# A change to a kernel

A Trainium2 kernel in raw Bass. Each change is traced through the code before it is run; then its result is given, and at the end why.

## The inputs

From the reference program:

~~~python
D_MODEL = 1024
BATCH = 1
SEQ = 256
DEPTH = 2
GRID_W = 64
CTX_LEN = 256
HEAD_DIM = 64
MLA_HEADS = D_MODEL // (2 * HEAD_DIM)
MLA_Q_RANK = 3 * D_MODEL // 8
MLA_KV_RANK = D_MODEL // 4
MLA_NOPE = HEAD_DIM
MLA_ROPE = HEAD_DIM // 2
MLA_QK = MLA_NOPE + MLA_ROPE
MLA_V = HEAD_DIM
NA_HEADS = D_MODEL // (2 * HEAD_DIM)
NA_WIN_ROWS = 8
NA_WIN_COLS = 16
D_IN = MLA_Q_RANK + MLA_KV_RANK + MLA_ROPE + 3 * NA_HEADS * HEAD_DIM
ROPE_THETA = 10000.0
Q_BLOCK = 128
CONV_WIDTH = 31
PEER_HEADS = 8
PEER_N_KEYS = 128
PEER_N_EXPERTS = PEER_N_KEYS * PEER_N_KEYS
PEER_TOPK = 16
PEER_KEY_DIM = 256
PEER_TOKEN_BLOCK = 128
EPS = 1e-6
CHUNK = 64
RMS_EPS = 1e-6
D_FF = 2816
DA_HEADS = 4
DA_HEAD_DIM = 64
DA_V_DIM = 2 * DA_HEAD_DIM
DA_WIDTH = DA_HEADS * DA_V_DIM
ML_HEADS = 4
ML_QK_DIM = 64
ML_V_DIM = 128
ML_WIDTH = ML_HEADS * ML_V_DIM
ML_CONV = 4
ML_QK_COLS = 2 * ML_HEADS * ML_QK_DIM
MIX_WIDTH = DA_WIDTH + ML_WIDTH
SPLIT_IDX = tuple(int(s) for s in np.cumsum(COLS)[:-1])
def setup_inputs(seed=0):
    out = dict(first_inputs(seed))
    for name, value in second_inputs(seed + 1).items():
        if name != "x":
            out[name + "_2"] = value
    return out
def setup_inputs(seed=0):
    import zlib
    import numpy as np
    out = dict(_drawn_inputs(seed))
    spreads = {}
    factors = {'g_norm1': 2.741,
     'mla_g_qa': 8.0,
     'mla_g_kva': 4.627,
     'mla_g_q': 8.0,
     'mla_g_k': 8.0,
     'na_g_q': 8.0,
     'na_g_k': 8.0,
     'na_rpb': 6.724,
     'conv_b_pw1': 18.234,
     'conv_b_ln': 8.297,
     'ml_conv_b_2': 7.95,
     'g_norm2': 3.027,
     'conv_b_dw': 8.0,
     'conv_g_ln': 2.979,
     'conv_b_pw2': 3.104}
    for name, (base, spread) in spreads.items():
        noise = np.random.default_rng([zlib.crc32(name.encode()), seed]).standard_normal(out[name].shape)
        drawn = base * np.exp(spread * noise) if base else spread * noise
        out[name] = jnp.asarray(drawn.astype(out[name].dtype))
    for name, factor in factors.items():
        out[name] = (out[name] * factor).astype(out[name].dtype)
    return out
~~~

## The kernel

This version passes the check below. Parts that the changes do not touch are left out, as marked.

~~~python
# ... lines 1 to 3 stand in the diff
import numpy as np
import concourse.bass as bass
from concourse import mybir
F32 = mybir.dt.float32
F32R = mybir.dt.float32r
U32 = mybir.dt.uint32
ALU = mybir.AluOpType
ACT = mybir.ActivationFunctionType
AX_X = mybir.AxisListType.X
P = 128
D = 1024
KC = D // P
T = 256
TB = T // P
S2 = 2 * T
GRID_W = 64
H = 8
NOPE, ROPE = 64, 32
QK = NOPE + ROPE
WIN_COLS, WIN_ROWS = 16, 8
TAPS = 31
NKEY = 128
# ... lines 26 to 42 left out
ADA_BANKS = [0, 1, 2, 3]
ADA_EARLY = 2
PICKS = H * TB * TOPK
SPAN = 4
GROUPS = PICKS // SPAN
PER_HEAD = GROUPS // H
# ... lines 49 to 54 stand in the diff
ADA_PARTS = [(0, 0, 4), (0, 4, 12), (1, 0, 4), (1, 4, 12)]
COL_GROUPS = 4
COL_WIDTH = P // COL_GROUPS
COLS_FIRST = 144
ALL_BANKS = [4, 5, 6, 7, 0, 1, 2, 3]
AHEAD = 4
SOFTMAX_AHEAD = AHEAD - 1
def columns():
    at, out = 0, {}
    sizes = [("c", 8), ("c_ctx", 8), ("b_ada", LAYERS * 48), ("g_norm1", LAYERS * 8), ("g_norm2", LAYERS * 8),
             ("g_qa", 3), ("g_kva", 2), ("g_q", 1), ("g_k", 1), ("na_g_q", 1), ("na_g_k", 1),
             ("b_pw1", 16), ("w_dw", 8 * TAPS), ("b_dw", 8), ("g_ln", 8), ("b_ln", 8), ("b_pw2", 8),
# ... lines 67 to 72 left out
COL, NCOL = columns()
def constants():
    at, out = 0, {}
    for name, n in [("ident", P), ("ones", P), ("zeros", P), ("pair", P), ("iota", P), ("rot_da", P),
# ... lines 77 to 133 left out
    def product(self, tile=None):
        return self.products(1, 1, [tile])[0]
# ... lines 136 to 156 left out
def make_plan():
    plan = Plan()
# ... lines 159 to 162 left out
        before, plan.bank_set = plan.bank_set, banks
        rows = plan.products(len(tiles) // 4, 1, tiles[3::4])
        plan.bank_set = [turn_bank]
        out["ada", part] = tiles, rows, plan.product(tiles[-1])
        plan.bank_set = before
# ... lines 168 to 172 left out
    a["norm"] = [plan.product() for _ in range(2)]
# ... lines 174 to 187 left out
    a["qup"] = [plan.product() for _ in range(3)] + [plan.product(a["t_qup"][2])]
    a["t_kvup"] = plan.tiles(2)
    a["kup"] = [plan.product() for _ in range(8)]
    a["vm"] = [plan.product() for _ in range(3)] + [plan.product(a["t_kvup"][1])]
# ... lines 192 to 194 left out
    a["hn"][0] = [plan.product() for _ in range(counts[0])]
    a["hn"][1] = [plan.product() for _ in range(counts[1])]
    a["rope_q"] = [plan.product() for _ in range(4)]
    a["hn"][2] = [plan.product() for _ in range(counts[2])]
    a["hn"][3] = [plan.product() for _ in range(counts[3])]
    a["rope_k"] = [plan.product() for _ in range(4)]
    a["hn"][4] = [plan.product() for _ in range(counts[4])]
    a["order"] = attention_order(32, 4)
    plan.bank_set = ALL_BANKS
    for step in a["order"]:
        a[step] = plan.product()
    plan.bank_set = STREAM_BANKS
# ... lines 207 to 210 left out
    def peer(l):
# ... lines 212 to 220 left out
        a["query"], a["keys"] = [None] * H, [None] * H
        plan.bank_set = PEER_BANKS
        def query(h):
            a["query"][h] = [plan.product(t) for t in a["t_query"][2 * h:2 * h + 2]]
        def keys(h):
            a["keys"][h] = plan.product()
        query(0)
        a["rows"] = [plan.product() for _ in range(4)]
        keys(0)
        for h in range(1, LEAD):
            query(h)
        for h in range(1, LEAD):
            keys(h)
        for n in range(GROUPS):
            h = n // PER_HEAD + LEAD
            if n % PER_HEAD == SPAN and h < H:
                query(h)
                keys(h)
        a["back"] = [plan.product() for _ in range(4)]
        plan.bank_set = STREAM_BANKS
        out["peer", l] = a
        out["end", ("peer", l)] = plan.index
    peer(0)
    a = {"norm": plan.product()}
# ... lines 245 to 250 stand in the diff
    a["pw2"] = [plan.product(t) for t in a["t_pw2"]]
    out["conv"] = a
    out["end", ("conv", 0)] = plan.index
    peer(1)
    def ffn(f):
        a = {"norm": plan.product()}
# ... lines 257 to 263 left out
    for l in range(LAYERS):
# ... lines 265 to 269 left out
        a["gate"] = plan.product(a["t_gate"])
        a["t_vd"] = plan.tiles(4)
        a["t_vl"] = plan.tiles(4)
        a["rope"] = [plan.product() for _ in range(4)]
        a["order"] = attention_order(2 * DA_H, 2)
        plan.bank_set = ALL_BANKS
# ... lines 276 to 282 left out
        plan.bank_set = STREAM_BANKS
        a["sub"] = [plan.product() for _ in range(4)]
# ... lines 285 to 290 left out
def bass_two_blocks(nc, stream, x_cols, ctx_cols, cols_in, const_in, tab_attn, tab_mix, rpb_windows, keys_in,
                    experts_u, experts_v, out):
    plan, PL = make_plan()
    exp_scale_m = QK ** -0.5
    exp_scale_n = NOPE ** -0.5
    with ExitStack() as ctx:
        def sb(name, shape, dt=F32):
            return ctx.enter_context(nc.sbuf_tensor(name, shape, dt))
        def sem(name):
            return ctx.enter_context(nc.semaphore(name))
# ... lines 301 to 310 left out
        cols = sb("cols", [P, NCOL])
# ... lines 312 to 324 left out
        def bank(pr):
            return ps[:, pr.bank, :]
        def col(name, k=0, n=1, rows=slice(0, P)):
            return cols[rows, COL[name][0] + k:COL[name][0] + k + n]
        def const(name, rows=slice(0, P), a=0, b=None):
            first, n = CON[name]
            return con[rows, first + a:first + (n if b is None else b)]
        def carve(sizes):
            at, got = 0, {}
            for name, n in sizes:
                got[name] = arena[:, at:at + n]
                at += n
            assert at <= T * NKEY, at
            return got
        A = carve([("a2", KC * S2), ("ctx", KC * T), ("cq", 3 * T), ("ckv", 2 * S2), ("kr", S2),
# ... lines 340 to 363 left out
        R = carve([("keys", 2 * H * NKEY), ("hb", TB * D), ("q", LEAD * 2 * T), ("s", LEAD * TB * 2 * NKEY),
                   ("s2", TB * 2 * NKEY), ("tv", 64), ("ti", 64), ("tf", 64), ("cand", TB * 256), ("cand2", TB * 256),
                   ("bv", 32), ("bp", 32), ("ab", 128), ("eq", TB * 256), ("res", 64), ("inv", 1), ("idx", PICKS),
                   ("gate", PICKS), ("raw", PICKS), ("act", PICKS), ("w", PICKS), ("diag", DIAGS * P),
                   ("u", U_RING * D), ("v", V_RING * D)])
        sub_keys = R["keys"].rearrange("p (m n) -> p m n", m=2 * H)
        h_rows = R["hb"].rearrange("p (b n) -> p b n", b=TB)
        pq = R["q"].rearrange("p (r e t) -> p r e t", r=LEAD, e=2)
        score = R["s"].rearrange("p (r b e k) -> p r b e k", r=LEAD, b=TB, e=2)
        score2 = R["s2"].rearrange("p (b e k) -> p b e k", b=TB, e=2)
        top_v = R["tv"].rearrange("p (b e k) -> p b e k", b=TB, e=2)
        top_i = R["ti"].bitcast(U32).rearrange("p (b e k) -> p b e k", b=TB, e=2)
        top_f = R["tf"].rearrange("p (b e k) -> p b e k", b=TB, e=2)
        cand = R["cand"].rearrange("p (b k) -> p b k", b=TB)
        cand2 = R["cand2"].rearrange("p (b k) -> p b k", b=TB)
        best = R["bv"].rearrange("p (b k) -> p b k", b=TB)
        best_p = R["bp"].bitcast(U32).rearrange("p (b k) -> p b k", b=TB)
        ab_u = R["ab"][:, 0:64].bitcast(U32).rearrange("p (e n) -> p e n", e=2)
        ab_f = R["ab"][:, 64:128].rearrange("p (e b k) -> p e b k", e=2, b=TB)
        eq = R["eq"].rearrange("p (b k a) -> p b k a", b=TB, k=TOPK)
        pick = R["res"].rearrange("p (e b k) -> p e b k", e=2, b=TB)
        expert = R["idx"].bitcast(U32)
        gate, act_raw, act_out, act_w = R["gate"], R["raw"], R["act"], R["w"]
        diag = R["diag"].rearrange("p (r n) -> p r n", r=DIAGS)
        u_ring = R["u"].rearrange("p (r n) -> p r n", r=U_RING)
        v_ring = R["v"].rearrange("p (r n) -> p r n", r=V_RING)
        y_rows = sq[:, :].rearrange("p (b n) -> p b n", b=2 * TB)
# ... lines 391 to 398 stand in the diff
        M = carve([("z", 16 * T), ("vd", TB * 512), ("vl", TB * 512), ("tab", 6 * T), ("rt", 2 * 2 * T),
                   ("sh", AHEAD * 2 * T), ("pr", AHEAD * 2 * T), ("dif", AHEAD * T), ("pt", 2 * 2 * T), ("y", KC * T),
                   ("cv", 4 * T), ("g", 10 * T), ("ut", 8), ("arg", 4 * T), ("e", 4 * T), ("w", 4 * T),
                   ("emn", 2 * T), ("den", 2 * T)])
        z = M["z"].rearrange("p (c t) -> p c t", c=16)
        vd = M["vd"].rearrange("p (b n) -> p b n", b=TB)
# ... lines 405 to 474 left out
        u_landed = [sem(f"u_landed{r}") for r in range(U_RING)]
        v_landed = [sem(f"v_landed{r}") for r in range(V_RING)]
        dot_done = sem("dot_done")
        gelu_done = sem("gelu_done")
        weighed = sem("weighed")
        diag_ready = sem("diag_ready")
        v_used = sem("v_used")
        y_copied = sem("y_copied")
        act_ready = sem("act_ready")
# ... lines 484 to 489 stand in the diff
        lam_sum = sem("lam_sum")
        lam_exp = sem("lam_exp")
        v_mix = sem("v_mix")
        da_roped = sem("da_roped")
        half_done = sem("half_done")
        da_max = sem("da_max")
# ... lines 496 to 512 left out
        def wait_product(eng, pr, i=0, back=0):
            sems = tile_done if pr.on_tile else bank_ready
            eng.wait_ge(sems[pr.unit], pr.ready_per * i + (pr.ready - back * pr.ready_per))
        def wait_taken(eng, pr, i=0):
            eng.wait_ge(bank_taken[pr.bank], pr.use + pr.per * i)
# ... lines 518 to 523 left out
        def taken(ins, pr):
            ins.then_inc(bank_taken[pr.bank], 1)
# ... lines 526 to 553 left out
        def _(sp):
            sp.dma_start(cols[:, 0:COLS_FIRST], cols_in[:, 0:COLS_FIRST]).then_inc(cols_first, 16)
            def load(slot, before, index):
                if not (isinstance(before, int) and before == 0):
                    sp.wait_ge(tile_done[slot], before)
                sp.dma_start(weights[:, slot:slot + 1, :],
                             stream[bass.ds(index, 1)].rearrange("o p n -> p o n")).then_inc(slot_loaded[slot], 16)
            loads = [x for x in plan.loads if x[2] < n_tiles]
            k = 0
            while k < len(loads):
                if isinstance(loads[k][0], list):
                    uses, times, first = loads[k]
                    with sp.Fori(0, times) as i:
# ... lines 567 to 582 left out
                if groups > 1:
                    with sp.Fori(0, groups) as i:
# ... lines 585 to 597 left out
        def _(pool):
            def attn():
# ... lines 600 to 605 left out
                for b in range(TB):
# ... lines 607 to 609 left out
                    pool.tensor_tensor(nb[:, b], nb[:, b], mask.to_broadcast([P, T // GRID_W, H, GRID_W]), ALU.add).then_inc(nb_ready, 1)
            def peer(l):
                base = PICKS * l
                for n in range(GROUPS + 1):
                    if n < GROUPS:
                        if n % SPAN == 0:
                            pool.wait_ge(expert_ready, CHOICES * l + n // SPAN + 1)
                        for k in range(SPAN * n, SPAN * (n + 1)):
                            if base + k >= U_RING:
                                pool.wait_ge(dot_done, base + k - U_RING + 1)
                            pool.indirect_dma_start(
                                out=u_ring[:, k % U_RING, :], out_offset=None, in_=experts_u[l],
                                in_offset=bass.IndirectOffsetOnAxis(ap=expert[:, k:k + 1], axis=0)) \
                                .then_inc(u_landed[k % U_RING], 16)
# ... lines 624 to 637 left out
        def _(act):
# ... lines 639 to 641 left out
            act.dma_start(cols[:, COLS_FIRST:NCOL], cols_in[:, COLS_FIRST:NCOL]).then_inc(consts_loaded, 16)
            def load_tables():
                n_rows = T // GRID_W
                act.dma_start(A["tab"], tab_attn).then_inc(table_loaded, 16)
                for r in range(n_rows):
                    half = slice(GRID_W * (r % 2), GRID_W * (r % 2 + 1))
# ... lines 648 to 651 left out
            act.activation(cond[:, :, 0], col("c", 0, KC), ACT.Silu).then_inc(cond_ready, 1)
            act.activation(cond[:, :, 1], col("c_ctx", 0, KC), ACT.Silu).then_inc(cond_ready, 1)
# ... lines 654 to 673 left out
            def inverse_root(pr, dst, n, rows=P):
                wait_product(act, pr)
                act.activation(dst, bank(pr)[0:rows, 0:dst.shape[-1]], ACT.Ln, scale=1.0 / n,
                               bias=const("eps", slice(0, rows))).then_inc(root_log, 1)
                logs[0] += 1
                act.wait_ge(root_log, logs[0])
                taken(act.activation(dst, dst, ACT.Exp, scale=-0.5), pr)
            def root(pr, key):
                inverse_root(pr, rstd[:, NORMS[key] % 2, :], D)
            def shift(key, dst, shift_col):
                for c in range(KC):
                    act.wait_ge(scaled_ready, FEEDS[key] - KC + c + 1)
                    act.activation(dst(c), dst(c), ACT.Identity, bias=shift_col(c)).then_inc(a_ready, 1)
            def split_high(key, pl, i, o, used=None):
                t, turn = stream_tile(pl, i, o)
                act.wait_ge(slot_loaded[t.unit], 16 * value(t, turn))
                for half in range(2):
                    if used is not None:
                        used[half]()
                    part = slice(HALF * half, HALF * (half + 1))
                    act.activation(w_hi[:, o % 2, part], weights[:, t.unit, part], ACT.Copy).then_inc(hi_ready, 1)
            def split_high_input(key, ready):
                for c in range(KC):
                    act.wait_ge(a_ready, ready - KC + c + 1)
                    act.activation(a_hi[:, c, :], a_in[:, c, :], ACT.Copy).then_inc(a_hi_ready, 1)
# ... lines 699 to 707 left out
            def copy_product(pr, dst, src, i=0):
                wait_product(act, pr, i)
                taken(act.activation(dst, src, ACT.Copy), pr)
            def attn():
# ... lines 712 to 729 left out
                for b in range(4):
                    act.activation(vn[:, b, :], ps[:, b, :], ACT.Copy).then_inc(vn_ready, 1)
# ... lines 732 to 768 left out
                def exps(i):
# ... lines 770 to 772 left out
                    if h < H:
                        ins = act.activation(probs[:, i % AHEAD, :], bank(pr), ACT.Exp, scale=exp_scale_m,
                                             bias=neg_max[:, i:i + 1], accum_out=row_sum[:, i:i + 1])
                        taken(ins, pr)
                    else:
                        act.activation(probs[:, i % AHEAD, :], shifted[:, i % AHEAD, :], ACT.Exp,
                                       bias=neg_max[:, i:i + 1], accum_out=row_sum[:, i:i + 1]).then_inc(exp_ready, 1)
                for what, i in softmax_order(4 * H, 4):
                    pr = pl[what, i]
                    if what == "S":
                        exps(i)
                    elif what == "T":
                        dst = p_turn[i // 2 % 4][:, :, P * (i % 2):P * (i % 2 + 1)]
# ... lines 786 to 791 stand in the diff
                base = PICKS * l
                act.wait_ge(h_ready, UPDATES[BEFORE[key]])
                act.dma_start(R["keys"], keys_in[l]).then_inc(keys_loaded, 16)
                square_input(h_res[:, :, :].rearrange("p c t -> p (c t)"), key)
                if l == 0:
                    ada_copy(2, 0)
# ... lines 798 to 804 left out
                def keys(h):
                    if h >= LEAD:
                        act.wait_ge(expert_ready, TB * (H * l + h - LEAD + 1))
                    pr = pl["keys"][h]
                    copy_product(pr, score[:, h % LEAD], bank(pr).rearrange("p (b e k) -> p b e k", b=TB, e=2))
                def gate_exps(c):
                    act.wait_ge(logits_ready, CHOICES * l + c + 1)
                    part = gate[:, TOPK * c:TOPK * (c + 1)]
# ... lines 813 to 817 left out
                def diagonals(n):
                    act.wait_ge(weighed, GROUPS * l + n + 1)
                    for k in range(SPAN * n, SPAN * (n + 1)):
                        if base + k >= DIAGS:
                            act.wait_ge(v_used, base + k - DIAGS + 1)
                        act.activation(diag[:, k % DIAGS, :], const("ident"), ACT.Copy,
                                       scale=act_w[:, k:k + 1]).then_inc(diag_ready, 1)
                query(0)
                for j, pr in enumerate(pl["rows"]):
                    wait_product(act, pr)
                    ins = act.activation(h_rows[:, j // 2, HALF * (j % 2):HALF * (j % 2 + 1)], bank(pr), ACT.Copy)
                    taken(ins, pr)
                keys(0)
# ... lines 831 to 835 left out
                for h in range(1, LEAD):
                    keys(h)
                gate_exps(0)
                gate_exps(1)
                for n in range(GROUPS + 1):
                    if n < GROUPS:
# ... lines 842 to 847 stand in the diff
                    if n % PER_HEAD == SPAN and h < H:
                        query(h)
                        keys(h)
                act.preload_act_table_set(ROOT_SET)
                for b in range(TB):
                    act.wait_ge(v_used, base + PICKS - TOPK * (TB - 1 - b))
                    for half in range(2):
                        act.activation(y_rows[:, 2 * b + half, :], ps[:, 2 * b + half, :], ACT.Copy) \
                            .then_inc(y_copied, 1)
            def conv_phase():
# ... lines 858 to 870 stand in the diff
                act.wait_ge(centred, 1)
                act.activation(sq[:, :], V["acc"], ACT.Square).then_inc(centred, 1)
                inverse_root(pl["var"], rstd[:, 0, :], D)
                act.preload_act_table(ACT.Silu)
                for c in range(KC):
                    act.wait_ge(centred, 3 + c)
                    act.activation(a_in[:, c, :], acc[:, c, :], ACT.Silu, bias=col("b_ln", c)).then_inc(conv_act, 1)
                act.preload_act_table_set(ROOT_SET)
            def post_norm(pr, key, done, count):
                act.wait_ge(done, count)
# ... lines 881 to 884 left out
            def ffn(f):
# ... lines 886 to 912 left out
                with act.Fori(0, 5) as i:
# ... lines 914 to 918 left out
            def mix(l):
# ... lines 920 to 925 left out
                with act.Fori(0, 2) as i:
                    for q, pr in enumerate(pl["z"]):
                        copy_product(pr, z[:, bass.ds(i * 8 + q, 1), :], bank(pr)[:, 0:T].unsqueeze(1), i)
                act.wait_ge(gate_abs, l + 1)
                act.activation(grow[0:4, 2, :], grow[0:4, 2, :], ACT.Exp, scale=-1.0).then_inc(gate_e, 1)
# ... lines 931 to 933 left out
                for b in range(4):
                    dst = vd[:, b, :] if b < 2 else vl[:, b - 2, :]
                    act.activation(dst, ps[:, b, :], ACT.Copy).then_inc(v_mix, 1)
# ... lines 937 to 939 left out
                for what, i in softmax_order(2 * DA_H, 2):
                    pr = pl[what, i]
                    n = 8 * l + i
                    if what == "S":
                        act.wait_ge(da_max, n + 1)
                        for c in range(2):
                            ins = act.activation(da_pr[:, i % AHEAD, c, :], da_sh[:, i % AHEAD, c, :], ACT.Exp,
                                                 bias=da_stat[:, i % AHEAD, 2 + c:3 + c],
# ... lines 948 to 957 left out
                for h in range(ML_H):
                    pr = pl["spread", h]
                    act.wait_ge(ml_arg_ready, 4 * l + h + 1)
                    taken(act.activation(ml_emn[:, h % 2, :], bank(pr)[:, T:2 * T], ACT.Exp), pr)
                    for s in range(TB):
                        ins = act.activation(ml_e[:, h % 2, s, :], ml_arg[:, h % 2, s, :], ACT.Exp,
                                             bias=u_t[:, s, h:h + 1])
# ... lines 965 to 979 left out
        def _(pe):
            def claim(pr, i=0):
                if pr.use > 1:
                    pe.wait_ge(bank_taken[pr.bank], pr.use - 1 + pr.per * i)
            def loaded(t, i=0):
                pe.wait_ge(slot_loaded[t.unit], 16 * value(t, i))
            def finish(ins, pr):
                ins.then_inc(bank_ready[pr.bank], 1)
            def wt(t, k, a=0, b=P):
                return weights[:, t.unit, k * P + a:k * P + b]
            def linear(t, dst, rhs, i=0, start=True, chunks=None, a=0, b=P):
                loaded(t, i)
                for k in range(KC):
                    if chunks is not None:
                        pe.wait_ge(a_ready, chunks - KC + k + 1)
# ... lines 995 to 1005 left out
            def ada_block(part, q, i=0):
                tiles, rows, _ = PL["ada", part]
# ... lines 1008 to 1017 left out
            def ada_turn(part, q, i=0):
                _, rows, turned = PL["ada", part]
# ... lines 1020 to 1051 left out
            def attn():
# ... lines 1053 to 1191 left out
                for m, t in enumerate(pl["t_out"]):
                    pr = pl["out"][m]
                    claim(pr)
                    linear(t, bank(pr)[:, 0:T], lambda k: oT[:, k, :]).then_inc(tile_done[t.unit], 1)
            def zero_y():
                for b in range(4):
                    pe.matmul(ps[:, b, :], const("zeros"), h_res[:, 0:2, :], start=True, stop=False,
                              skip_group_check=True)
            def half_split(half, t, turn, count):
                if half == 0:
# ... lines 1202 to 1204 left out
            def first_matrix(pl, i, o, count, dst, chunks=None):
                t, turn = stream_tile(pl, i, o)
                for k in range(KC):
                    if k % 4 == 0:
                        half_split(k // 4, t, turn, count)
                    if chunks is not None:
                        pe.wait_ge(a_lo_ready, chunks + k + 1)
# ... lines 1212 to 1229 left out
            def peer(l):
                pl = PL["peer", l]
                base = PICKS * l
                if l == 0:
                    claim(PL["ada", 2][2])
# ... lines 1235 to 1241 left out
                def query(h):
                    for t, pr in zip(pl["t_query"][2 * h:2 * h + 2], pl["query"][h]):
                        claim(pr)
                        linear(t, bank(pr)[:, 0:T], lambda k: a_in[:, k, :]).then_inc(tile_done[t.unit], 1)
                def keys(h):
                    pr = pl["keys"][h]
                    claim(pr)
# ... lines 1249 to 1254 left out
                    finish(ins, pr)
                def values(n):
                    b = n % PER_HEAD // SPAN
                    for k in range(SPAN * n, SPAN * (n + 1)):
                        pe.wait_ge(diag_ready, base + k + 1)
                        pe.wait_ge(v_landed[k % V_RING], landed(l, k, V_RING))
                        for half in range(2):
                            ins = pe.matmul(ps[:, 2 * b + half, :], diag[:, k % DIAGS, :],
                                            v_ring[:, k % V_RING, HALF * half:HALF * (half + 1)],
# ... lines 1264 to 1271 left out
                keys(0)
# ... lines 1273 to 1278 left out
                for h in range(1, LEAD):
                    keys(h)
                for n in range(GROUPS):
                    h = n // PER_HEAD + LEAD
                    if n % PER_HEAD == SPAN and h < H:
                        query(h)
                        keys(h)
# ... lines 1286 to 1291 left out
            def conv_phase():
# ... lines 1293 to 1295 left out
                with pe.Fori(0, 2) as i:
                    for q, pr in enumerate(pl["pw1"]):
                        claim(pr, i)
                        for e in range(2):
                            t = pl["t_pw1"][2 * q + e]
                            linear(t, bank(pr)[:, T * e:T * (e + 1)], lambda k: a_in[:, k, :], i) \
# ... lines 1302 to 1308 stand in the diff
                pe.wait_ge(conv_act, KC)
                for m, t in enumerate(pl["t_pw2"]):
                    pr = pl["pw2"][m]
                    claim(pr)
                    linear(t, bank(pr)[:, 0:T], lambda k: a_in[:, k, :]).then_inc(tile_done[t.unit], 1)
            def ffn(f):
# ... lines 1315 to 1321 left out
                def first(q, i, chunks=None):
                    pr = gu[q % 2]
                    o = 3 * q - 1 if q else 0
                    claim(pr, i * 2 + q // 2)
                    first_matrix(pl, i, o, i * 12 + (split + o + 1), bank(pr)[:, 0:T], chunks).then_inc(part_used, 1)
                    finish(first_matrix(pl, i, o + 1, i * 12 + (split + o + 2), bank(pr)[:, T:2 * T]), pr)
# ... lines 1328 to 1331 left out
                with pe.Fori(0, 5) as i:
# ... lines 1333 to 1339 left out
            def mix(l):
# ... lines 1341 to 1343 left out
                with pe.Fori(0, 2) as i:
                    for t, pr in zip(pl["t_z"], pl["z"]):
                        claim(pr, i)
                        linear(t, bank(pr)[:, 0:T], lambda k: a_in[:, k, :], i).then_inc(tile_done[t.unit], 1)
                t, pr = pl["t_gate"], pl["gate"]
                claim(pr)
# ... lines 1350 to 1364 left out
                for c, pr in enumerate(pl["rope"]):
                    claim(pr)
                    finish(pe.matmul(bank(pr), const("rot_da"), z[:, 2 * c:2 * c + 2, :], start=True, stop=True), pr)
                pe.wait_ge(da_roped, l + 1)
                pe.wait_ge(v_mix, 4 * (l + 1))
                for what, i in pl["order"]:
                    pr = pl[what, i]
                    if what == "S":
                        h, qb = i // 2, i % 2
                        claim(pr)
# ... lines 1375 to 1381 left out
                        finish(ins, pr)
# ... lines 1383 to 1386 left out
                    else:
                        wait_taken(pe, pl["T", 2 * i + 1])
                        claim(pr)
# ... lines 1390 to 1392 left out
                        finish(ins, pr)
# ... lines 1394 to 1398 left out
                for h in range(ML_H):
                    pr = pl["spread", h]
                    claim(pr)
                    finish(pe.matmul(bank(pr), const("sel", slice(0, ML_H), P * h, P * (h + 1)),
# ... lines 1403 to 1405 left out
                    claim(pr)
# ... lines 1407 to 1409 left out
                    finish(ins, pr)
                    wait_taken(pe, pr)
                    pr = pl["num", h]
                    claim(pr)
# ... lines 1414 to 1432 left out
        def _(dve):
# ... lines 1434 to 1447 left out
            def ada(part):
# ... lines 1449 to 1452 left out
                bias = col("b_ada", 48 * l + first, n).unsqueeze(2).to_broadcast([P, n, 2])
# ... lines 1454 to 1467 left out
            def split_low(key, pl, i, o):
                t, _ = stream_tile(pl, i, o)
                period = len(pl["t_body"])
                for half in range(2):
                    dve.wait_ge(hi_ready, i * (2 * period) + (2 * (SPLIT_BASE[key] + o) + half + 1))
                    part = slice(HALF * half, HALF * (half + 1))
                    dve.tensor_tensor(w_lo[:, o % 2, part], weights[:, t.unit, part],
                                      w_hi[:, o % 2, part].bitcast(F32), ALU.subtract) \
                        .then_inc(lo_first if half == 0 else tile_done[t.unit], 1)
# ... lines 1477 to 1486 left out
            def attn():
# ... lines 1488 to 1510 left out
                def rope(products, src):
                    for c, pr in enumerate(products):
                        x = src(c)
                        tmp = rope_tmp[NOPE:QK, :].rearrange("p (h t) -> p h t", h=2)
# ... lines 1515 to 1567 left out
                for m, pr in enumerate(pl["out"]):
                    wait_product(dve, pr)
                    taken(dve.scalar_tensor_tensor(out=h_res[:, m, :], in0=bank(pr)[:, 0:T], scalar=mod[:, 0, 16 + m, 0:1],
                                                   in1=h_res[:, m, :], op0=ALU.mult, op1=ALU.add), pr)
                wait_taken(dve, pl["out"][7])
                dve.sem_inc(h_ready, 1)
            def peer(l):
# ... lines 1575 to 1593 left out
                def choose(c):
                    h, b = c // TB, c % TB
                    wait_taken(dve, pl["keys"][h])
# ... lines 1597 to 1599 left out
                    link(dve.tensor_tensor(cand[:, b].rearrange("p (i j) -> p i j", i=TOPK),
                                           top_v[:, b, 0, :].unsqueeze(2).to_broadcast([P, TOPK, TOPK]),
                                           top_v[:, b, 1, :].unsqueeze(1).to_broadcast([P, TOPK, TOPK]), ALU.add))
                    top16([(cand[:, b, :], cand2[:, b, :], best[:, b, :], best_p[:, b, :])])
                    part = gate[:, TOPK * c:TOPK * (c + 1)]
# ... lines 1605 to 1610 left out
                    for e in range(2):
                        link(dve.tensor_tensor(eq[:, b], const("iota", a=0, b=TOPK).unsqueeze(1)
# ... lines 1613 to 1618 left out
                    dve.scalar_tensor_tensor(out=expert[:, TOPK * c:TOPK * (c + 1)], in0=pick[:, 0, b],
                                             scalar=float(NKEY), in1=pick[:, 1, b], op0=ALU.mult,
                                             op1=ALU.add).then_inc(expert_ready, 1)
                def settle(c):
                    part = gate[:, TOPK * c:TOPK * (c + 1)]
                    dve.wait_ge(gate_exp, CHOICES * l + c + 1)
                    link(dve.reduce_sum(R["inv"], part, AX_X))
                    link(dve.reciprocal(R["inv"], R["inv"]))
                    link(dve.tensor_tensor(part, part, R["inv"].to_broadcast([P, TOPK]), ALU.mult))
                def dots(n):
                    b = n % PER_HEAD // SPAN
                    for k in range(SPAN * n, SPAN * (n + 1)):
                        u = u_ring[:, k % U_RING, :]
                        dve.wait_ge(u_landed[k % U_RING], landed(l, k, U_RING))
                        dve.scalar_tensor_tensor(out=u, in0=u, scalar=1.0, in1=h_rows[:, b, :], op0=ALU.mult,
                                                 op1=ALU.mult, accum_out=act_raw[:, k:k + 1]).then_inc(dot_done, 1)
                def weigh(n):
                    part = slice(SPAN * n, SPAN * (n + 1))
                    dve.wait_ge(gelu_done, GROUPS * l + n + 1)
                    dve.tensor_tensor(act_w[:, part], act_out[:, part], gate[:, part], ALU.mult).then_inc(weighed, 1)
# ... lines 1639 to 1641 left out
                for n in range(GROUPS):
# ... lines 1643 to 1649 left out
                weigh(GROUPS - 1)
                if l == 0:
                    ada(2)
                for j, pr in enumerate(pl["back"]):
                    wait_product(dve, pr)
                    for i in range(2):
                        c = 2 * j + i
                        ins = dve.scalar_tensor_tensor(out=h_res[:, c, :], in0=bank(pr)[:, T * i:T * (i + 1)],
                                                       scalar=mod[:, l, 40 + c, 0:1], in1=h_res[:, c, :],
                                                       op0=ALU.mult, op1=ALU.add)
                    taken(ins, pr)
                wait_taken(dve, pl["back"][3])
                dve.sem_inc(h_ready, 1)
            def conv_phase():
                pl = PL["conv"]
                half = TAPS // 2
                dve.memset(padded[:, :, 0:half], 0.0)
# ... lines 1667 to 1696 stand in the diff
                                               scalar=-1.0 / D, in1=acc, op0=ALU.mult, op1=ALU.add), pr)
                wait_taken(dve, pr)
                dve.sem_inc(centred, 1)
                wait_taken(dve, pl["var"])
                for c in range(KC):
                    dve.scalar_tensor_tensor(out=acc[:, c, :], in0=acc[:, c, :], scalar=col("g_ln", c),
                                             in1=rstd[:, 0, :], op0=ALU.mult, op1=ALU.mult).then_inc(centred, 1)
                ada(3)
                for m, pr in enumerate(pl["pw2"]):
                    wait_product(dve, pr)
                    tmp = pw_tmp[:, m % 2, :]
                    taken(dve.tensor_scalar(tmp, bank(pr)[:, 0:T], col("b_pw2", m), mod[:, 1, 16 + m, 0:1], ALU.add,
                                            ALU.mult), pr)
                    wait_taken(dve, pr)
                    link(dve.tensor_tensor(h_res[:, m, :], h_res[:, m, :], tmp, ALU.add))
                dve.sem_inc(h_ready, 1)
            def post_norm(key, pr, l, g, scale):
                r = inverse(key, pr)
                for c in range(KC):
                    ins = dve.scalar_tensor_tensor(out=a_in[:, c, :], in0=y_acc[:, c, :],
                                                   scalar=col("gains", 48 * l + 8 * g + c), in1=r, op0=ALU.mult,
                                                   op1=ALU.mult)
                link(ins)
                dve.scalar_tensor_tensor(out=h_res[:, :, :], in0=a_in[:, :, :], scalar=scale, in1=h_res[:, :, :],
                                         op0=ALU.mult, op1=ALU.add).then_inc(h_ready, 1)
            def ffn(f):
# ... lines 1723 to 1726 left out
                apply_norm(("ffn_" + "ab"[j], l), pl["norm"], lambda c: h_res[:, c, :],
                           lambda c: col("gains", 48 * l + 32 * j + c), lambda c: a_in[:, c, :], a_ready)
                split_low_input(("ffn", f))
                gu = pl["gu"]
                def gated(q, i):
# ... lines 1732 to 1736 left out
                    taken(dve.tensor_tensor(v_hi[:, q % 2, :], a, up, ALU.mult), pr)
# ... lines 1738 to 1750 left out
                with dve.Fori(0, 5) as i:
# ... lines 1752 to 1755 left out
            def mix(l):
                pl = PL["mix", l]
                lam_init = 0.8 - 0.6 * math.exp(-0.3 * l)
                apply_norm(("mix", l), pl["norm"], lambda c: h_res[:, c, :], lambda c: col("gains", 48 * l + 16 + c),
                           lambda c: a_in[:, c, :], a_ready)
                lam = col("lam", 256 * l, 256).rearrange("p (g e n) -> p g e n", g=2, e=2)
                tmp = small[:, 96:224].rearrange("p (g n) -> p g n", g=2)
                link(dve.tensor_tensor(tmp, lam[:, :, 0, :], lam[:, :, 1, :], ALU.mult))
                dve.reduce_sum(small[:, 32:34], tmp, AX_X).then_inc(lam_sum, 1)
                dve.tensor_scalar(small[:, 36:37], col("subln", l), 1.0 - lam_init, None, ALU.mult)
                dve.wait_ge(lam_exp, l + 1)
                dve.scalar_tensor_tensor(out=small[:, 37:38], in0=small[:, 35:36], scalar=-lam_init,
                                         in1=small[:, 34:35], op0=ALU.add, op1=ALU.subtract)
                neg_lam = small[:, 37:38]
                pr = pl["gate"]
# ... lines 1771 to 1773 left out
                dve.tensor_scalar(g(0), bank(pr)[rows, 0:T], col("b_i", l, rows=rows), None, ALU.add)
                taken(dve.tensor_scalar(g(1), bank(pr)[rows, T:2 * T], col("b_f", l, rows=rows), None, ALU.add), pr)
# ... lines 1776 to 1781 left out
                dve.tensor_scalar(g(2), g(2), 1.0, None, ALU.add).then_inc(gate_e1, 1)
                dve.wait_ge(gate_ln, l + 1)
                link(dve.tensor_tensor(g(4), g(4), g(3), ALU.subtract))
                link(dve.tensor_tensor_scan(g(3), g(5), g(4), 0.0, ALU.mult, ALU.add))
# ... lines 1786 to 1791 left out
                for c, pr in enumerate(pl["rope"]):
                    tmp = da_rt[:, c % 2]
                    x = z[:, 2 * c:2 * c + 2, :]
                    wait_product(dve, pr)
                    taken(dve.tensor_tensor(tmp, bank(pr).rearrange("p (c t) -> p c t", c=2),
# ... lines 1797 to 1799 left out
                    ins = dve.tensor_tensor(x, x, tmp, ALU.add)
                ins.then_inc(da_roped, 1)
                for c in range(4):
                    ins = dve.tensor_scalar(conv[:, c, :], z[:, 8 + c, :], col("ml_w", 16 * l + 4 * c + 3),
# ... lines 1804 to 1840 left out
                for h in range(ML_H):
                    pr = pl["spread", h]
                    wait_product(dve, pr)
                    dve.tensor_tensor(ml_arg[:, h % 2], bank(pr)[:, 0:T].unsqueeze(1).to_broadcast([P, TB, T]),
                                      causal, ALU.add).then_inc(ml_arg_ready, 1)
# ... lines 1846 to 2013 left out
    for half in range(2):
# ... lines 2015 to 2031 left out
def kernel(**inputs):
# ... lines 2033 to 2035 left out
    plan, _ = make_plan()
# ... lines 2037 to 2065 left out
~~~

## The check

Each version is built for the chip and then run in the instruction-level simulator with its race detector on. The run must end, and the outputs must be finite and agree with the reference within bounds. A version can fail by a data race, a semaphore race, a deadlock, NaN or inf, wrong values, a read of memory that it has not written, or a refusal by the build. The simulator fills memory that was never written with NaN and refuses most reads of bytes that still belong to an earlier tile.

## Change 1, to the kernel above

~~~diff
--- before.py
+++ after.py
@@ -1,3 +1,4 @@
+import itertools
 import math
 from collections import namedtuple
 from contextlib import ExitStack
@@ -49,6 +50,8 @@
 CHOICES = TB * H
 CHOOSE_AT = {SPAN * i: i + TB for i in range(CHOICES - TB)}
 LEAD = 3
+TAPPED = [5, 6, 7]
+EARLY_TAPS = 16
 U_RING = 8
 V_RING = 12
 DIAGS = 8
@@ -245,6 +248,7 @@
     a["t_pw1"] = plan.tiles(8, 2)
     a["pw1"] = plan.products(4, 2, a["t_pw1"][1::2])
     ada(3, [1, 2, 3], 0)
+    a["taps"] = [plan.product() for _ in TAPPED]
     a["mean"] = plan.product()
     a["var"] = plan.product()
     a["t_pw2"] = plan.tiles(8)
@@ -391,8 +395,11 @@
         act_ring = sq[:, 0:2 * T].rearrange("p (b t) -> p b t", b=2)
         v_full = sq[:, 2 * T:4 * T].rearrange("p (b t) -> p b t", b=2)
         PAD = T + TAPS - 1
-        V = carve([("pad", KC * PAD), ("acc", KC * T), ("sg", 4 * T), ("tmp", 2 * T)])
+        V = carve([("diags", EARLY_TAPS * P), ("pad", KC * PAD), ("acc", KC * T), ("sg", 4 * T), ("tmp", 2 * T)])
         padded = V["pad"].rearrange("p (c t) -> p c t", c=KC)
+        tap_diags = [R[name][:, P * k:P * (k + 1)] for name, n in (("keys", EARLY_TAPS), ("u", U_RING * KC), ("v", 2 * KC))
+                     for k in range(n)]
+        assert len(tap_diags) >= TAPS * len(TAPPED)
         acc = V["acc"].rearrange("p (c t) -> p c t", c=KC)
         sig = V["sg"].rearrange("p (b t) -> p b t", b=4)
         pw_tmp = V["tmp"].rearrange("p (b t) -> p b t", b=2)
@@ -484,6 +491,9 @@
         w_ready = sem("w_ready")
         sig_ready = sem("sig_ready")
         conv_ready = sem("conv_ready")
+        tap_diag = sem("tap_diag")
+        gated_ready = sem("gated_ready")
+        taps_copied = sem("taps_copied")
         tap_done = sem("tap_done")
         centred = sem("centred")
         conv_act = sem("conv_act")
@@ -786,6 +796,10 @@
                         copy_product(pr, dst, bank(pr).rearrange("p (k t) -> p k t", k=4))
                     else:
                         copy_product(pr, oT[:, i, :], bank(pr)[:, 0:T])
+            def tap_diagonal(k):
+                c, j = TAPPED[k // TAPS], k % TAPS
+                act.activation(tap_diags[k], const("ident"), ACT.Copy, scale=col("w_dw", TAPS * c + j)) \
+                    .then_inc(tap_diag, 1)
             def peer(l):
                 pl = PL["peer", l]
                 key = f"peer{l}"
@@ -842,6 +856,8 @@
                         gelu(n)
                     if n:
                         diagonals(n - 1)
+                    if l == 0 and GROUPS - EARLY_TAPS <= n < GROUPS:
+                        tap_diagonal(n - GROUPS + EARLY_TAPS)
                     if n in CHOOSE_AT:
                         gate_exps(CHOOSE_AT[n])
                     h = n // PER_HEAD + LEAD
@@ -858,13 +874,23 @@
                 pl = PL["conv"]
                 pre_norm(pl["norm"], "conv")
                 act.preload_act_table(ACT.Sigmoid)
+                for k in range(EARLY_TAPS, EARLY_TAPS + KC):
+                    tap_diagonal(k)
                 shift("conv", lambda c: a_in[:, c, :], lambda c: mod[:, 1, c, 0:1])
-                with act.Fori(0, 2) as i:
+                left = iter(range(EARLY_TAPS + KC, TAPS * len(TAPPED)))
+                for i in range(2):
                     for q, pr in enumerate(pl["pw1"]):
                         wait_product(act, pr, i)
                         act.wait_ge(bank_taken[pr.bank], i * pr.per + (pr.use - 1))
                         act.activation(sig[:, q, :], bank(pr)[:, T:2 * T], ACT.Sigmoid,
-                                       bias=cols[:, bass.ds(i * 4 + (COL["b_pw1"][0] + 8 + q), 1)]).then_inc(sig_ready, 1)
+                                       bias=col("b_pw1", 4 * i + 8 + q)).then_inc(sig_ready, 1)
+                        for k in itertools.islice(left, KC + 1):
+                            tap_diagonal(k)
+                for c, pr in zip(TAPPED, pl["taps"]):
+                    wait_product(act, pr)
+                    taken(act.activation(acc[:, c, :], bank(pr)[:, 0:T], ACT.Identity, bias=col("b_dw", c)), pr)
+                wait_taken(act, pl["taps"][-1])
+                act.sem_inc(taps_copied, 1)
                 for q in range(len(PL["ada", 3][1])):
                     ada_copy(3, q)
                 act.preload_act_table_set(ROOT_SET)
@@ -1302,7 +1328,16 @@
                                 .then_inc(tile_done[t.unit], 1)
                 claim(PL["ada", 3][2])
                 ada_blocks(3)
+                pe.wait_ge(gated_ready, KC)
+                for n, (c, pr) in enumerate(zip(TAPPED, pl["taps"])):
+                    claim(pr)
+                    for j in range(TAPS):
+                        pe.wait_ge(tap_diag, TAPS * n + j + 1)
+                        ins = pe.matmul(bank(pr)[:, 0:T], tap_diags[TAPS * n + j], padded[:, c, j:j + T],
+                                        start=(j == 0), stop=(j == TAPS - 1))
+                    finish(ins, pr)
                 pe.wait_ge(conv_ready, 1)
+                pe.wait_ge(taps_copied, 1)
                 sum_squares(pl["mean"], lambda k: acc[:, k, :], KC)
                 pe.wait_ge(centred, 2)
                 sum_squares(pl["var"], lambda k: sq[:, k * T:(k + 1) * T], KC)
@@ -1667,30 +1702,38 @@
                 dve.memset(padded[:, :, half + T:PAD], 0.0)
                 apply_norm("conv", pl["norm"], lambda c: h_res[:, c, :], lambda c: gain[:, 3, c:c + 1],
                            lambda c: a_in[:, c, :], scaled_ready)
-                with dve.Fori(0, 2) as i:
+                def gate(i):
                     for q, pr in enumerate(pl["pw1"]):
-                        dve.wait_ge(sig_ready, i * 4 + (q + 1))
-                        taken(dve.scalar_tensor_tensor(
-                            out=padded[:, bass.ds(i * 4 + q, 1), half:half + T].rearrange("p c t -> p (c t)"),
-                            in0=bank(pr)[:, 0:T], scalar=cols[:, bass.ds(i * 4 + (COL["b_pw1"][0] + q), 1)],
-                            in1=sig[:, q, :], op0=ALU.add, op1=ALU.mult), pr)
+                        c = 4 * i + q
+                        dve.wait_ge(sig_ready, c + 1)
+                        ins = dve.scalar_tensor_tensor(out=padded[:, c, half:half + T], in0=bank(pr)[:, 0:T],
+                                                       scalar=col("b_pw1", c), in1=sig[:, q, :], op0=ALU.add,
+                                                       op1=ALU.mult)
+                        taken(ins, pr)
                     wait_taken(dve, pl["pw1"][3], i)
-                    n = 0
+                    dve.sem_inc(gated_ready, 4)
+                done = [0]
+                def taps(chunks):
                     for j in range(TAPS):
-                        for q in range(4):
-                            a = acc[:, bass.ds(i * 4 + q, 1), :].rearrange("p c t -> p (c t)")
-                            x = padded[:, bass.ds(i * 4 + q, 1), j:j + T].rearrange("p c t -> p (c t)")
-                            w = cols[:, bass.ds(i * (4 * TAPS) + (COL["w_dw"][0] + TAPS * q + j), 1)]
+                        for k, c in enumerate(chunks):
+                            x = padded[:, c, j:j + T]
+                            w = col("w_dw", TAPS * c + j)
                             if j == 0:
-                                ins = dve.tensor_scalar(a, x, w, cols[:, bass.ds(i * 4 + (COL["b_dw"][0] + q), 1)],
-                                                        ALU.mult, ALU.add)
+                                ins = dve.tensor_scalar(acc[:, c, :], x, w, col("b_dw", c), ALU.mult, ALU.add)
                             else:
-                                dve.wait_ge(tap_done, i * (4 * TAPS) + (n - 3))
-                                ins = dve.scalar_tensor_tensor(out=a, in0=x, scalar=w, in1=a, op0=ALU.mult, op1=ALU.add)
+                                dve.wait_ge(tap_done, done[0] - len(chunks) + 1)
+                                ins = dve.scalar_tensor_tensor(out=acc[:, c, :], in0=x, scalar=w, in1=acc[:, c, :],
+                                                               op0=ALU.mult, op1=ALU.add)
                             ins.then_inc(tap_done, 1)
-                            n += 1
-                dve.wait_ge(tap_done, KC * TAPS)
+                            done[0] += 1
+                gate(0)
+                taps([0, 1])
+                gate(1)
+                taps([2, 3, 4])
+                assert done[0] == TAPS * (KC - len(TAPPED))
+                dve.wait_ge(tap_done, TAPS * (KC - len(TAPPED)))
                 dve.sem_inc(conv_ready, 1)
+                dve.wait_ge(taps_copied, 1)
                 pr = pl["mean"]
                 wait_product(dve, pr)
                 taken(dve.scalar_tensor_tensor(out=acc, in0=bank(pr)[:, 0:T].unsqueeze(1).to_broadcast([P, KC, T]),
~~~

### Trace

1. Hunks in order.
 - `itertools` import; `TAPPED = [5, 6, 7]`, `EARLY_TAPS = 16`.
 - Plan: three `taps` products after `ada(3, [1, 2, 3], 0)`, before `mean`.
 - Carve `V` gets a leading `diags` of 2048 floats; `tap_diags` is cut from `R["keys"]`, `R["u"]`, `R["v"]`.
 - New semaphores `tap_diag`, `gated_ready`, `taps_copied`.
 - ScalarE: `tap_diagonal`, called in trips n = 48 to 63 of `peer(0)` and in `conv_phase`; `pw1` loop unrolled; three tap-product copies placed before the `ada_copy(3, q)` loop.
 - TensorE: 93 tap matmuls after `ada_blocks(3)`; a new `taps_copied` wait.
 - VectorE: loop split into `gate`/`taps` for chunks 0 to 4; new wait on `taps_copied`.

2. Arena arithmetic. `R`: keys 0..2048, hb ..4096, q ..5632, s ..7168, s2 ..7680, tv/ti/tf ..7872, cand ..8384, cand2 ..8896, bv/bp ..8960, ab ..9088, eq ..9600, res ..9664, inv 9665, idx ..9921, four 256-wide buffers ..10945, diag ..11969, u ..20161, v ..32449. `V`: diags 0..2048, pad (8 × 286) ..4336, acc ..6384, sg ..7408, tmp ..7920. The diagonals are 16 + 64 + 16 = 96, at least 93, in 0..2048, 11969..20161 and 20161..22209. None meets pad, acc, sg or tmp. Both carves stay under 32768.

3. Do the early diagonals overwrite keys still being read? `GROUPS` is 64 and `PER_HEAD` is 8, so the last `keys(h)` is h = 7 at n = 36. ScalarE copies that product after `wait_product` at n = 36 and writes the first diagonal at n = 48. The matmul that read `sub_keys` has finished by then.

4. Diagonals 16 to 79 land in the u ring. ScalarE's final `gelu` precedes them; its body is left out, though its `gelu_done` gates the final `weigh`, which feeds `diagonals(63)` through `weighed`. VectorE's dots come earlier in its strict FIFO. Diagonals 80 to 92 land in v slots 0 and 1; ScalarE has already passed `act.wait_ge(v_used, base + PICKS - TOPK * (TB - 1 - b))`, at 256 for b = 1. Refills for `peer(1)` need `expert_ready` of layer 1, which VectorE raises after `taps_copied`. Closed as far as printed.

5. Tap diagonal counts. Early 0..15, then 16..23, then 9 per `pw1` product over 8 products: 72 slots for the remaining 69. All 93 are issued before the tap copies. TensorE's waits run `TAPS * n + j + 1`, from 1 to 93, and the last is reachable. Product n = 1, j = 0 waits 32 and uses diagonal 31, which is `TAPPED[1]`, tap 0. The indices agree.

6. Padding and gate. `gate(0)` waits `sig_ready` 1..4, then raises `gated_ready` to 4; `gate(1)` waits 5..8 and raises it to 8. TensorE waits 8. Window `j:j+T` at j = 30 ends at 286, the padded row's width. The edge memsets precede the gates on VectorE, whose queue is FIFO; the `wait_taken` before the increment follows the last gate write.

7. VectorE tap counts. Chunks [0, 1]: the second tap of chunk 0 waits 2 - 2 + 1 = 1. The switch to [2, 3, 4] starts at 62; its j = 0 writes have no wait and need none, while the next tap waits 65 - 3 + 1 = 63, exactly the first write of chunk 2. The final wait is 155 = 31 × 5. `acc` chunks 5 to 7 come only from ScalarE, and `taps_copied` gates TensorE's `mean` sums over `acc` and VectorE's update of `acc` with the mean.

8. Does the delayed `gate(1)` block anyone? TensorE's second `pw1` trip needs the banks released by `gate(0)`, which runs before `taps([0, 1])`. ScalarE's second sigmoid needs the same releases. Progress continues.

9. Now the orders around part 3 of the ada work. TensorE: `pw1` loop, `claim(PL["ada", 3][2])`, `ada_blocks(3)`, then `pe.wait_ge(gated_ready, KC)` and the tap products. ScalarE after the change: `pw1` loop, `wait_product(act, pr)` for the three tap products, `act.sem_inc(taps_copied, 1)`, and only then `ada_copy(3, q)`. Can `ada_blocks(3)` finish with no `ada_copy(3, ...)` done?

10. Count the row products. `ADA_PARTS[3] = (1, 4, 12)` reads as blocks 4 to 12 of layer 1. A layer has 48 bias columns of 128 outputs, 6144 outputs in all; with K = 1024 that is 48 weight tiles of 128 × 1024, or 12 groups of four. The plan makes `plan.products(len(tiles) // 4, 1, tiles[3::4])`, so part 3 has 8 row products, in `banks`, which the call gives as `[1, 2, 3]`. Eight products over three banks: rows 0, 1, 2 take one bank each; row 3 must reuse a bank of the first three.

11. `claim` is `pe.wait_ge(bank_taken[pr.bank], pr.use - 1 + ...)`, so row 3 needs the release of an earlier row in that bank. The ScalarE loop over `len(PL["ada", 3][1])` calls `ada_copy(3, q)` once per row product, the evident taker. Bodies of `ada_block`, `ada_turn`, `ada_blocks` and `ada_copy` are partly left out. The turn supports the same need: `ada_turn` uses `rows` and `turned`, no other turn stands in `conv_phase`, and matmul operands must come from SBUF, since the Trainium skill (TensorE page) gives TensorE no PSUM read port. A turn therefore needs an engine copy of the rows first.

12. Follow the stop. TensorE has filled three rows and waits for `bank_taken` of the first. ScalarE sits at `wait_product(act, pl["taps"][0])`, whose increment hangs on a matmul behind TensorE's wait. ScalarE's queue is strict FIFO, so `ada_copy(3, 0)` cannot pass that wait. VectorE finishes chunks 0 to 4, raises `conv_ready`, then stops at `taps_copied`. Previously ScalarE went from the sigmoids straight to `ada_copy(3, q)`, so rows drained as they came.

13. Weighing. Memory placement, diagonal counts and tap waits hold on the printed lines. The cycle of steps 9 to 12 does not depend on timing: TensorE needs ScalarE's ada copies before the taps, ScalarE needs the taps before the ada copies. The reservation is the omitted ada helpers. The run is forecast to stop in `conv_phase` as a deadlock.

Verdict before the run: it deadlocks (chance of passing: 6 in 100).

### Result

The version deadlocked.

~~~text
DeadlockException: Deadlock detected!
simulate(): machine quiescent with 24 timeline(s) still parked — deadlock:
  Core 0: ACT waits for PE, PE waits for ACT.
  The program has branches, so an instruction said to be still to come may never run.
  Core 0: ACT is stuck at I-5578 (Activation, kernel.py:891): bank_ready6 (Sem119) is 23 and must be >= 24. PE I-10404 (Matmult, kernel.py:1336) would add 1, but comes 117 instructions after I-10224, where PE is stuck; 29 more instructions would add to it.
  Core 0: PE is stuck at I-10224 (Matmult, kernel.py:1050): bank_taken3 (Sem124) is 13 and must be >= 14. ACT I-5586 (Activation, kernel.py:720) would add 1, but comes 4 instructions after
~~~

## Trying a fix

Step 12 found this cycle: ACT at kernel.py:891 needs bank_ready6 at 24 from PE's tap matmul, line 1336; PE at 1050 needs bank_taken3 at 14 from ACT line 720. The message is cut there. ScalarE must run its ada copies before the tap copies, matching TensorE's order.

~~~diff
--- before.py
+++ after.py
@@ -887,4 +887,6 @@
                         for k in itertools.islice(left, KC + 1):
                             tap_diagonal(k)
+                for q in range(len(PL["ada", 3][1])):
+                    ada_copy(3, q)
                 for c, pr in zip(TAPPED, pl["taps"]):
                     wait_product(act, pr)
@@ -892,6 +894,4 @@
                 wait_taken(act, pl["taps"][-1])
                 act.sem_inc(taps_copied, 1)
-                for q in range(len(PL["ada", 3][1])):
-                    ada_copy(3, q)
                 act.preload_act_table_set(ROOT_SET)
                 act.wait_ge(centred, 1)
~~~

ScalarE now drains the row products while TensorE is in `ada_blocks(3)`, so TensorE reaches the taps, whose 93 diagonals were all issued earlier. `taps_copied` then releases `mean`. The plan already lists part 3 before `taps`, so no bank count changes. VectorE's `ada(3)` stays after `var`, as in the passing kernel. The remaining risk is a race or wrong value that the stop hid, in the diagonals' reuse of the rings or in left-out helpers; the printed waits cover those places. Chance of passing: 86 in 100.

The patched version passed the check.

The run confirms that `conv_phase` ends in the simulator with `ada_copy(3, q)` ahead of the tap copies; the patched version was not run on a chip. The patch cures the fault, since every wait stays and only ScalarE's order changes. It gives up no part of the change: TensorE already ran `ada_blocks(3)` before the taps.

## Why change 1 failed

The deciding rule comes from the message and the code, together with the Trainium skill's PSUM page: ScalarE's queue is strict FIFO and matmuls start in program order, so neither queue can pass its blocked head. Before the change, ScalarE went from the sigmoids straight to `ada_copy(3, q)`, so nothing it awaited there lay behind `ada_blocks(3)`. The waits depend on no timing, so by those ordering rules a chip would hang too (not run).

The trace in hindsight. The forecast was right, and steps 9 and 12 decided it. The recount holds: diagonals end at 22209 inside the arena, the ScalarE diagonals total 93, the VectorE taps total 155. Steps 10 to 12 rested on left-out helpers, and "TensorE has filled three rows" stays unproven. By the hunk offsets, line 1050 of the changed file is line 1024 of the earlier one, among the left-out lines that follow the head of `ada_turn` and outside `ada_block`. A turn's wait for a copied row, as in step 11, is therefore likelier than the claim of a fourth row in steps 10 and 12, though the line itself is not printed. Line 720 is line 710 of the earlier file, the activation in `copy_product`, which `ada_copy` likely calls. The failing run settles the doubt of step 11, that TensorE needs a ScalarE release inside the ada work. The patched version settles steps 2 to 8 for the simulator only.

To carry over. When a change inserts a wait for a new TensorE product into ScalarE's queue, compare the order of the product groups on both engines: the copies that release PSUM banks for TensorE's earlier work must come before that wait.
